# A change to a kernel

A Trainium2 kernel in raw Bass for eight cores. Each change is traced through the code before it is run; then its result is given, and at the end why.

## The inputs

From the reference program:

~~~python
D_MODEL = 1024
BATCH = 4
SEQ = 8192
DEPTH = 2
A_WIDTH = D_MODEL // 2
CONV_WIDTH = 3
B_WIDTH = D_MODEL // 2
POOL_WINDOWS = (2, 4, 8, 16)
B_GROUPS = len(POOL_WINDOWS)
B_GROUP_DIM = B_WIDTH // B_GROUPS
EVEN_IN = 4 * A_WIDTH + 2 * B_WIDTH
EVEN_MIX = A_WIDTH + B_WIDTH
C_WIDTH = D_MODEL
C_HEADS = 8
C_HEAD_DIM = C_WIDTH // C_HEADS
CHUNK = 128
ODD_IN = 3 * C_WIDTH
N_EVEN = (DEPTH + 1) // 2
N_ODD = DEPTH // 2
EPS = 1e-6
def setup_inputs(seed: int = 0) -> dict:
    key = jax.random.key(seed)
    ks = jax.random.split(key, 16)
    f32 = jnp.float32
    nrm = lambda k, shape, s: jax.random.normal(k, shape, f32) * s
    return {
        "x": nrm(ks[0], (BATCH, SEQ, D_MODEL), 1.0),
        "pre_norm": 1.0 + nrm(ks[1], (DEPTH, D_MODEL), 0.05),
        "post_norm": 1.0 + nrm(ks[2], (DEPTH, D_MODEL), 0.05),
        "even_w_in": nrm(ks[3], (N_EVEN, D_MODEL, EVEN_IN), D_MODEL ** -0.5),
        "even_conv_w": nrm(ks[4], (N_EVEN, CONV_WIDTH, A_WIDTH), CONV_WIDTH ** -0.5),
        "even_pool_w": nrm(ks[5], (N_EVEN, B_GROUPS, B_GROUP_DIM, B_GROUP_DIM), B_GROUP_DIM ** -0.5),
        "even_pool_scale": 1.0 + nrm(ks[6], (N_EVEN, B_WIDTH), 0.1),
        "even_w_out": nrm(ks[7], (N_EVEN, EVEN_MIX, D_MODEL), EVEN_MIX ** -0.5),
        "odd_w_in": nrm(ks[8], (N_ODD, D_MODEL, ODD_IN), D_MODEL ** -0.5),
        "odd_ln_g": 1.0 + nrm(ks[9], (N_ODD, C_WIDTH), 0.05),
        "odd_ln_b": nrm(ks[10], (N_ODD, C_WIDTH), 0.02),
        "odd_w_s": nrm(ks[11], (N_ODD, C_HEADS, CHUNK, CHUNK), CHUNK ** -0.5),
        "odd_b_s": 1.0 + nrm(ks[12], (N_ODD, C_HEADS, CHUNK), 0.1),
        "odd_w_out": nrm(ks[13], (N_ODD, C_WIDTH, D_MODEL), C_WIDTH ** -0.5),
    }
~~~

## The kernel

This version passes the check below.

~~~python
import numpy as np
import concourse.bass as bass
import concourse.mybir as mybir
from concourse.bass_utils import run_bass_kernel_spmd
from contextlib import ExitStack
F32 = mybir.dt.float32
BF16 = mybir.dt.bfloat16
AF = mybir.ActivationFunctionType
ALU = mybir.AluOpType
NCORES = 8
D = 1024
T = 256
NT = 16
HAL = 16
EPS = 1e-6
NA = 115
NA2 = 384
def _chunk_order(layer):
    if layer == 0:
        a = lambda j: [j, 8 + j, 4 + j, 12 + j]
        b = lambda j: [16 + j, 20 + j]
        return a(0) + a(1) + b(0) + b(1) + b(2) + b(3) + a(2) + a(3)
    o = list(range(8, 16))
    for h in range(8):
        o += [h, 16 + h]
    return o
def _permute_w_in(w, layer):
    cols = np.concatenate([np.arange(n * 128, (n + 1) * 128) for n in _chunk_order(layer)])
    return np.ascontiguousarray(w[:, cols])
def _blocks():
    sizes, rem = [], NT
    while rem > 0:
        g = 3 if (rem >= 3 and rem != 4) else 2 if rem >= 2 else 1
        sizes.append(g)
        rem -= g
    out, t0 = [], 0
    for g in sizes:
        for l in range(2):
            for ti in range(t0, t0 + g):
                out.append((ti, l))
        t0 += g
    return out
BLOCKS = _blocks()
def _order():
    st = [("pre", -1, 0), ("tr", -1, 0)]
    for k in (0, 1):
        st += [("pre", k, 0), ("pre", k, 1), ("tr", k, 0), ("tr", k, 1)]
    for kind, j in (("A", 0), ("A", 1), ("B", 0), ("B", 1), ("B", 2), ("B", 3), ("A", 2), ("A", 3)):
        st += [(kind, -1, j), (kind, 0, j), (kind, 1, j)]
    st += [("pre", 2, 0), ("pre", 2, 1), ("out", 0, 0), ("tr", 2, 0), ("out", 0, 1), ("tr", 2, 1)]
    for k in range(2, len(BLOCKS)):
        last = k + 1 == len(BLOCKS)
        if BLOCKS[k][1] == 0:
            groups = [(kind, k, j) for j in range(4) for kind in ("A", "B")]
        else:
            st += [("V", k, 0), ("V", k, 1)]
            groups = [("H", k, h) for h in range(8)]
        for g, group in enumerate(groups):
            st.append(group)
            if g == 0:
                st.append(("out", k - 1, 0))
            if g == 2:
                st.append(("out", k - 1, 1))
            if not last and g in (3, 4):
                st.append(("pre", k + 1, g - 3))
            if not last and g in (5, 6):
                st.append(("tr", k + 1, g - 5))
    n = len(BLOCKS) - 1
    return st + [("out", n, 0), ("out", n, 1)]
ORDER = _order()
def _numbered(kinds):
    return {s: n + 1 for n, s in enumerate(s for s in ORDER if s[0] in kinds)}
def build_nc():
    TOK = NT * T
    nc = bass.Bass("TRN2", target_bir_lowering=False, dynamic_dma_scratch_size=4096)
    dt = nc.dram_tensor
    x_d = dt("x", [TOK, D], F32, kind="ExternalInput").ap()
    xh_d = dt("xh", [HAL, D], F32, kind="ExternalInput").ap()
    cst_d = dt("cst", [128, NA], F32, kind="ExternalInput").ap()
    cst2_d = dt("cst2", [128, NA2], F32, kind="ExternalInput").ap()
    gpo_d = dt("gpo", [128, 2 * D], F32, kind="ExternalInput").ap()
    bsb_d = dt("bsb", [128, D], F32, kind="ExternalInput").ap()
    wst_d = dt("wst", [128, 8, 128], F32, kind="ExternalInput").ap()
    plw_d = dt("plw", [128, 4, 128], F32, kind="ExternalInput").ap()
    win_d = [dt(f"win{l}", [D, 3 * D], F32, kind="ExternalInput").ap() for l in range(2)]
    wout_d = [dt(f"wout{l}", [D, D], F32, kind="ExternalInput").ap() for l in range(2)]
    out_d = dt("out", [TOK, D], F32, kind="ExternalOutput").ap()
    es = ExitStack()
    with es:
        def sb(name, shape, dtype):
            return es.enter_context(nc.sbuf_tensor(name, shape, dtype))
        def ps(name, shape, dtype):
            return es.enter_context(nc.psum_tensor(name, shape, dtype))
        def sem(name):
            return es.enter_context(nc.semaphore(name))
        Win = [sb(f"Win{l}", [128, 8, 3 * D], BF16) for l in range(2)]
        Wout = [sb(f"Wout{l}", [128, 8, D], BF16) for l in range(2)]
        xres = [sb(f"xres{i}", [128, 2, D], F32) for i in range(3)]
        xs = [sb(f"xs{i}", [128, 2, D], BF16) for i in range(2)]
        hT = [sb(f"hT{i}", [128, 8, T], BF16) for i in range(2)]
        yT = [sb(f"yT{i}", [128, 8, T], BF16) for i in range(2)]
        hTh = sb("hTh", [128, 8, HAL], BF16)
        hbuf = [sb(f"hbuf{j}", [128, HAL + T], F32) for j in range(4)]
        xpbuf = [sb(f"xpbuf{j}", [128, HAL + T], F32) for j in range(4)]
        tmpa = [sb(f"tmpa{i}", [128, T], F32) for i in range(2)]
        tmps = [sb(f"tmps{i}", [128, T], F32) for i in range(2)]
        tmpc = [sb(f"tmpc{i}", [128, T], F32) for i in range(2)]
        tmph = [sb(f"tmph{i}", [128, T], F32) for i in range(2)]
        tmpv = [sb(f"tmpv{i}", [128, T], F32) for i in range(2)]
        tmpz = [sb(f"tmpz{i}", [128, T], F32) for i in range(2)]
        tmpw = [sb(f"tmpw{i}", [128, HAL + T], F32) for i in range(2)]
        tmpo = [sb(f"tmpo{i}", [128, T], F32) for i in range(2)]
        junk = [sb(f"junk{i}", [128, 512], BF16) for i in range(2)]
        pooled = sb("pooled", [128, T], BF16)
        cst = sb("cstA", [128, NA], F32)
        gpo = sb("gpo_sb", [128, 2, D], F32)
        cterm = sb("cterm", [128, 8, 128], F32)
        wsT = sb("wsT_bf", [128, 8, 128], BF16)
        plw = sb("plw_bf", [128, 4, 128], BF16)
        identb = sb("identb", [128, 128], BF16)
        small = sb("small", [128, 192], F32)
        psT = [ps(f"psT{i}", [128, D], BF16) for i in range(2)]
        psG = [ps(f"psG{i}", [128, 512], F32) for i in range(4)]
        psO = [ps(f"psO{i}", [128, 512], F32) for i in range(2)]
        s_cst, s_mask, s_ones, s_halo, s_bsb, s_wst, s_plw, s_gpo = [
            sem(n) for n in ("cst_in", "mask_in", "ones_in", "halo_in", "bsb_in", "wst_in", "plw_in", "gpo_in")]
        s_x = [sem(f"x_in{i}") for i in range(3)]
        s_st = [sem(f"stored{i}") for i in range(3)]
        s_w = [[sem(f"w{l}{g}_in") for g in range(4)] for l in range(2)]
        s_zero, s_rcnt, s_ident, s_masked, s_rows, s_cterm = [
            sem(n) for n in ("zeroed", "rcnt_done", "ident_done", "masked", "rowsums", "cterm_done")]
        p_tr, p_in0, p_in1, p_mix, p_v, p_sv, p_out = [
            sem(n) for n in ("pe_tr", "pe_in0", "pe_in1", "pe_mix", "pe_v", "pe_sv", "pe_out")]
        a_sq, a_xs, a_xa, a_za, a_xp, a_zp, a_vn0, a_vn1, a_zh, a_po = [
            sem(n) for n in ("act_sq", "act_xs", "act_xa", "act_za", "act_xp", "act_zp", "act_vn0", "act_vn1",
                             "act_zh", "act_po")]
        d_var, d_xs, d_hT, d_halo, d_h, d_g, d_c1, d_c2, d_xh, d_sum, d_pool, d_edge, d_yb, d_bn, d_agg, d_lnv, d_nm, \
            d_sv, d_uz, d_ps, d_pv, d_to = [
                sem(n) for n in ("dve_var", "dve_xs", "dve_hT", "dve_halo", "dve_h", "dve_g", "dve_c1", "dve_c2",
                                 "dve_xh", "dve_sum", "dve_pool", "dve_edge", "dve_yb", "dve_bn", "dve_agg",
                                 "dve_lnv", "dve_nm", "dve_sv", "dve_uz", "dve_ps", "dve_pv", "dve_to")]
        g_r, g_c0, g_ya, g_lr, g_yh, g_pr, g_add = [
            sem(n) for n in ("pool_r", "pool_c0", "pool_ya", "pool_lr", "pool_yh", "pool_pr", "pool_add")]
        block = es.enter_context(nc.Block())
        cwc = lambda j, k: cst[:, 16 + j * 3 + k:17 + j * 3 + k]
        pscl = lambda j: cst[:, 28 + j:29 + j]
        lngc = lambda h: cst[:, 32 + h:33 + h]
        lnbc = lambda h: cst[:, 40 + h:41 + h]
        neghalf = cst[:, 112:113]
        rcnt = lambda g: small[:, 128 + g * 16:144 + g * 16]
        identf = tmpa[0][:, 0:128]
        maskv = tmpa[0][:, 128:256]
        onesf = tmpa[1][:, 0:128]
        wstf = xres[2][:, 1, :].rearrange("p (h t) -> p h t", h=8)
        cpos = [{n: p for p, n in enumerate(_chunk_order(l))} for l in range(2)]
        slot = lambda k: max(k, 0) % 2
        xbuf = lambda k: 2 if k < 0 else BLOCKS[k][0] % 3
        c_ss = lambda k, tt: small[:, slot(k) * 56 + tt:slot(k) * 56 + tt + 1]
        c_var = lambda k, tt: small[:, slot(k) * 56 + 2 + tt:slot(k) * 56 + 3 + tt]
        c_r = lambda k, tt: small[:, slot(k) * 56 + 4 + tt:slot(k) * 56 + 5 + tt]
        c_po = lambda k, tt, i: small[:, slot(k) * 56 + 8 + tt * 4 + i:slot(k) * 56 + 9 + tt * 4 + i]
        c_ln = lambda k, tt, a, b: small[:, slot(k) * 56 + 16 + tt * 20 + a:slot(k) * 56 + 16 + tt * 20 + b]
        nPre, nTr, nA, nB, nV, nH, nOut = [_numbered((kind,)) for kind in ("pre", "tr", "A", "B", "V", "H", "out")]
        realA = {s: n + 1 for n, s in enumerate(s for s in ORDER if s[0] == "A" and s[1] >= 0)}
        realB = {s: n + 1 for n, s in enumerate(s for s in ORDER if s[0] == "B" and s[1] >= 0)}
        groups = [s for s in ORDER if s[0] in ("A", "B", "V", "H")]
        pair = {s: n % 2 for n, s in enumerate(groups)}
        full = [s for s in groups if s[1] >= 0]
        nIn0 = _numbered(("A", "B", "H"))
        nIn1 = {s: n + 1 for n, s in enumerate(s for s in full if s[0] != "V")}
        sums_upto, total = {}, 0
        for s in ORDER:
            if s[0] == "B" and s[1] >= 0:
                total += s[2] + 1
                sums_upto[s] = total
        block_of = {b: k for k, b in enumerate(BLOCKS)}
        prev_full = {}
        last_in_pair = {}
        for s in groups:
            prev_full[s] = last_in_pair.get((pair[s], 1))
            last_in_pair[(pair[s], 1)] = s if s[1] >= 0 else prev_full[s]
        prev_any = {s: groups[n - 2] if n >= 2 else None for n, s in enumerate(groups)}
        @block.sync
        def _(e):
            e.dma_start(out=cst[:, :], in_=cst_d[:, :]).then_inc(s_cst, 16)
            e.dma_start(out=tmpa[0][:, 0:256], in_=cst2_d[:, 0:256]).then_inc(s_mask, 16)
            e.dma_start(out=tmpa[1][:, 0:128], in_=cst2_d[:, 256:384]).then_inc(s_ones, 16)
            e.dma_start(out=xres[2][0:HAL, 0, :], in_=xh_d[:, :]).then_inc(s_halo, 16)
            def load(ti):
                src = x_d[ti * T:(ti + 1) * T, :].rearrange("(tt p) d -> p tt d", p=128)
                e.dma_start(out=xres[ti % 3][:, :, :], in_=src).then_inc(s_x[ti % 3], 16)
            load(0)
            load(1)
            e.dma_start(out=cterm[:, :, :], in_=bsb_d.rearrange("p (h t) -> p h t", h=8)).then_inc(s_bsb, 16)
            e.dma_start(out=wstf, in_=wst_d[:, :, :]).then_inc(s_wst, 16)
            e.dma_start(out=gpo[:, :, :], in_=gpo_d.rearrange("p (l d) -> p l d", l=2)).then_inc(s_gpo, 16)
            e.wait_ge(a_xs, nPre["pre", -1, 0])
            e.wait_ge(d_xs, nPre["pre", -1, 0])
            e.wait_ge(s_masked, 9)
            e.wait_ge(s_rows, 2)
            load(2)
            for s in ORDER:
                if s[0] == "out" and s[2] == 1 and BLOCKS[s[1]][1] == 1:
                    ti = BLOCKS[s[1]][0]
                    e.wait_ge(g_add, 4 * nOut[s])
                    dst = out_d[ti * T:(ti + 1) * T, :].rearrange("(tt p) d -> p tt d", p=128)
                    e.dma_start(out=dst, in_=xres[ti % 3][:, :, :]).then_inc(s_st[ti % 3], 16)
                    if ti + 3 < NT:
                        e.wait_ge(s_st[ti % 3], 16 * (ti // 3 + 1))
                        load(ti + 3)
            for b in range(3):
                e.wait_ge(s_st[b], 16 * len(range(b, NT, 3)))
        @block.tensor
        def _(e):
            def w_ready(l, p):
                e.wait_ge(s_w[l][p // 8], 32)
            def chunk(k, l, n, dst, signal=None, count=0):
                p = cpos[l][n]
                if k < 2 or BLOCKS[k] == (0, 1):
                    w_ready(l, p)
                for dk in range(8):
                    rhs = hTh[:, dk, :] if k < 0 else hT[slot(k)][:, dk, :]
                    i = e.matmul(out=dst, lhsT=Win[l][:, dk, p * 128:(p + 1) * 128], rhs=rhs,
                                 start=(dk == 0), stop=(dk == 7))
                if signal is not None:
                    i.then_inc(signal, 1)
            def bank0_free(s):
                q = prev_any[s]
                if q is None:
                    return
                if q[0] == "A":
                    e.wait_ge(d_h, nA[q])
                elif q[0] == "B":
                    e.wait_ge(a_xp, nB[q])
                elif q[0] == "V":
                    e.wait_ge(a_vn0, nV[q])
                else:
                    e.wait_ge(d_uz, nH[q])
            def bank1_free(s):
                q = prev_full[s]
                if q is None:
                    return
                if q[0] == "A":
                    e.wait_ge(d_g, realA[q])
                elif q[0] == "B":
                    e.wait_ge(d_yb, realB[q])
                elif q[0] == "V":
                    e.wait_ge(a_vn1, nV[q])
                else:
                    e.wait_ge(a_zh, nH[q])
            def mix(s):
                e.wait_ge(a_zp, realB[s])
                e.wait_ge(d_pool, realB[s])
                if s[1] == 0:
                    e.wait_ge(d_edge, s_edge[s])
                e.matmul(out=psG[2 * pair[s] + 1][:, 256:512], lhsT=plw[:, s[2], :], rhs=pooled[:, :],
                         start=True, stop=True).then_inc(p_mix, 1)
            s_edge = {("B", 0, j): n + 1 for n, j in enumerate(range(4))}
            e.wait_ge(s_ones, 16)
            e.wait_ge(s_masked, 8)
            for h in range(8):
                i = e.matmul(out=psG[h // 4][:, (h % 4) * 128:(h % 4 + 1) * 128], lhsT=onesf, rhs=wstf[:, h, :],
                             start=True, stop=True)
                if h % 4 == 3:
                    i.then_inc(s_rows, 1)
            e.wait_ge(s_ident, 1)
            e.wait_ge(s_plw, 16)
            pend = None
            for s in ORDER:
                kind, k, j = s
                l = 0 if k < 0 else BLOCKS[k][1]
                if kind == "tr":
                    rows = HAL if k < 0 else 128
                    xk = xs[slot(k)]
                    e.wait_ge(a_xs, nPre["pre", k, j])
                    e.wait_ge(d_xs, nPre["pre", k, j])
                    if nTr[s] > 2:
                        e.wait_ge(d_hT, nTr[s] - 1 if nTr[s] == 3 else nTr[s] - 2)
                    elif nTr[s] == 2:
                        e.wait_ge(d_hT, 1)
                    for dk in range(8):
                        i = e.transpose(out=psT[j][:, dk * 128:dk * 128 + rows],
                                        in_=xk[0:rows, j, dk * 128:(dk + 1) * 128],
                                        identity=identb[0:rows, 0:rows])
                    i.then_inc(p_tr, 1)
                elif kind in ("A", "B"):
                    g0, g1 = psG[2 * pair[s]], psG[2 * pair[s] + 1]
                    W = HAL if k < 0 else T
                    if s == groups[0]:
                        e.wait_ge(s_cterm, 8)
                    e.wait_ge(d_hT, nTr["tr", k, 0 if k < 0 else 1])
                    bank0_free(s)
                    if kind == "A":
                        chunk(k, l, j, g0[:, 0:W])
                        chunk(k, l, 8 + j, g0[:, 256:256 + W], p_in0, 1)
                        if k >= 0:
                            bank1_free(s)
                            chunk(k, l, 4 + j, g1[:, 0:W])
                            chunk(k, l, 12 + j, g1[:, 256:256 + W], p_in1, 1)
                    else:
                        chunk(k, l, 16 + j, g0[:, 0:W], p_in0, 1)
                        if k >= 0:
                            bank1_free(s)
                            chunk(k, l, 20 + j, g1[:, 0:W], p_in1, 1)
                    if pend is not None:
                        mix(pend)
                        pend = None
                    if kind == "B" and k >= 0:
                        pend = s
                elif kind == "V":
                    if pend is not None:
                        mix(pend)
                        pend = None
                    e.wait_ge(d_hT, nTr["tr", k, 1])
                    if k < 6:
                        w_ready(1, 0)
                    for eh in range(2):
                        bank0_free(s) if eh == 0 else bank1_free(s)
                        dst = psG[2 * pair[s] + eh]
                        for hh in range(2):
                            for dk in range(8):
                                c = eh * 512 + hh * 256
                                i = e.matmul(out=dst[:, hh * 256:(hh + 1) * 256],
                                             lhsT=hT[slot(k)][:, dk, j * 128:(j + 1) * 128],
                                             rhs=Win[1][:, dk, c:c + 256], start=(dk == 0), stop=(dk == 7))
                        i.then_inc(p_v, 1)
                elif kind == "H":
                    g0, g1 = psG[2 * pair[s]], psG[2 * pair[s] + 1]
                    bank0_free(s)
                    chunk(k, 1, j, g0[:, 0:T], p_in0, 1)
                    bank1_free(s)
                    chunk(k, 1, 16 + j, g1[:, 0:T], p_in1, 1)
                    e.wait_ge(a_vn0 if j < 4 else a_vn1, nV["V", k, 1])
                    for tt in range(2):
                        i = e.matmul(out=g0[:, 256 + tt * 128:384 + tt * 128],
                                     lhsT=xs[slot(k)][:, tt, j * 128:(j + 1) * 128], rhs=wsT[:, j, :],
                                     start=True, stop=True)
                    i.then_inc(p_sv, 1)
                elif kind == "out":
                    if pend is not None and pend[1] == k:
                        mix(pend)
                        pend = None
                    if nOut[s] > 1:
                        e.wait_ge(d_to, 4 * (nOut[s] - 1))
                    if l == 0:
                        e.wait_ge(g_ya, max(realA["A", k, i] for i in range(4)))
                        e.wait_ge(d_yb, max(realB["B", k, i] for i in range(4)))
                    else:
                        e.wait_ge(g_yh, nH["H", k, 7])
                    if k < 3 or BLOCKS[k] == (0, 1):
                        e.wait_ge(s_w[l][3], 32)
                    for eh in range(2):
                        for hh in range(2):
                            for ck in range(8):
                                c = eh * 512 + hh * 256
                                i = e.matmul(out=psO[eh][:, hh * 256:(hh + 1) * 256],
                                             lhsT=yT[slot(k)][:, ck, j * 128:(j + 1) * 128],
                                             rhs=Wout[l][:, ck, c:c + 256], start=(ck == 0), stop=(ck == 7))
                        i.then_inc(p_out, 1)
        @block.scalar
        def _(e):
            e.wait_ge(s_zero, 9)
            e.wait_ge(s_rcnt, 1)
            for s in ORDER:
                kind, k, j = s
                l = 0 if k < 0 else BLOCKS[k][1]
                if kind == "pre":
                    rows = HAL if k < 0 else 128
                    xk = xs[slot(k)]
                    x_in = xres[xbuf(k)]
                    if k < 0:
                        e.wait_ge(s_halo, 16)
                    elif l == 0:
                        ti = BLOCKS[k][0]
                        e.wait_ge(s_x[ti % 3], 16 * (ti // 3 + 1))
                    else:
                        e.wait_ge(g_add, 4 * nOut["out", block_of[BLOCKS[k][0], 0], j])
                    if k == 0:
                        e.wait_ge(p_tr, nTr["tr", -1, 0])
                    if k >= 2:
                        e.wait_ge(p_tr, nTr["tr", k - 2, j])
                        if BLOCKS[k - 2][1] == 1:
                            e.wait_ge(p_sv, nH["H", k - 2, 7])
                    e.activation(out=xk[0:rows, j, :], in_=x_in[0:rows, j, :], func=AF.Square,
                                 accum_out=c_ss(k, j)[0:rows, :]).then_inc(a_sq, 1)
                    e.wait_ge(g_r, nPre[s])
                    e.activation(out=xk[0:rows, j, 0:512], in_=x_in[0:rows, j, 0:512], func=AF.Copy,
                                 scale=c_r(k, j)[0:rows, :]).then_inc(a_xs, 1)
                elif kind == "A":
                    g0, g1 = psG[2 * pair[s]], psG[2 * pair[s] + 1]
                    W = HAL if k < 0 else T
                    b = nA[s] % 2
                    e.wait_ge(p_in0, nIn0[s])
                    if nA[s] == 1:
                        e.wait_ge(s_ident, 1)
                        e.wait_ge(s_masked, 9)
                    if nA[s] == 2:
                        e.wait_ge(s_rows, 2)
                    if nA[s] > 2:
                        e.wait_ge(d_h, nA[s] - 2)
                    e.activation(out=tmpa[1 - b][:, 0:W], in_=g0[:, 0:W], func=AF.Copy).then_inc(a_xa, 1)
                    if k >= 0:
                        b = realA[s] % 2
                        e.wait_ge(p_in1, nIn1[s])
                        if realA[s] > 2:
                            e.wait_ge(g_ya, realA[s] - 2)
                        e.activation(out=tmps[b][:, :], in_=g1[:, 256:512], func=AF.Silu).then_inc(a_za, 1)
                elif kind == "B":
                    g0, g1 = psG[2 * pair[s]], psG[2 * pair[s] + 1]
                    W = HAL if k < 0 else T
                    e.wait_ge(p_in0, nIn0[s])
                    e.wait_ge(d_xh, max([realB[q] for q in realB if q[2] == j and nB[q] <= nB[s]], default=0)) \
                        if k >= 0 else None
                    lo = T if k < 0 else HAL
                    e.activation(out=xpbuf[j][:, lo:lo + W] if k >= 0 else xpbuf[j][:, T:T + HAL], in_=g0[:, 0:W],
                                 func=AF.Copy).then_inc(a_xp, 1)
                    if k >= 0:
                        b = realB[s] % 2
                        e.wait_ge(p_in1, nIn1[s])
                        if realB[s] > 2:
                            e.wait_ge(d_yb, realB[s] - 2)
                        e.activation(out=tmpz[b][:, :], in_=g1[:, 0:T], func=AF.Silu).then_inc(a_zp, 1)
                elif kind == "V":
                    for eh in range(2):
                        e.wait_ge(d_nm, nV[s])
                        e.activation(out=xs[slot(k)][:, j, eh * 512:(eh + 1) * 512], in_=psG[2 * pair[s] + eh][:, :],
                                     func=AF.Identity, bias=c_ln(k, j, 16, 17),
                                     scale=c_ln(k, j, 15, 16)).then_inc(a_vn0 if eh == 0 else a_vn1, 1)
                elif kind == "H":
                    b = nH[s] % 2
                    e.wait_ge(p_in1, nIn1[s])
                    if nH[s] > 2:
                        e.wait_ge(g_yh, nH[s] - 2)
                    e.activation(out=tmph[b][:, :], in_=psG[2 * pair[s] + 1][:, 0:T],
                                 func=AF.Silu).then_inc(a_zh, 1)
                elif kind == "out":
                    for eh in range(2):
                        e.wait_ge(p_out, 2 * nOut[s] - 1 + eh)
                        if nOut[s] > 1:
                            e.wait_ge(a_po, 2 * nOut[s] - 3 + eh)
                        e.activation(out=junk[eh][:, :], in_=psO[eh][:, :], func=AF.Square,
                                     accum_out=c_po(k, j, eh)).then_inc(a_po, 1)
        @block.vector
        def _(e):
            def sum_count(s, n):
                return sums_upto[s] - s[2] - 1 + n
            e.wait_ge(s_cst, 16)
            e.wait_ge(s_zero, 1)
            e.reciprocal(out=small[:, 128:192], in_=cst[:, 48:112]).then_inc(s_rcnt, 1)
            e.wait_ge(s_mask, 16)
            e.tensor_copy(out=identb[:, :], in_=identf).then_inc(s_ident, 1)
            e.wait_ge(s_wst, 16)
            for h in range(8):
                e.tensor_tensor(out=wstf[:, h, :], in0=wstf[:, h, :], in1=maskv, op=ALU.mult).then_inc(s_masked, 1)
            e.wait_ge(s_masked, 8)
            e.tensor_copy(out=wsT[:, :, :], in_=wstf).then_inc(s_masked, 1)
            e.wait_ge(s_bsb, 16)
            for h in range(8):
                e.wait_ge(s_rows, 1 + h // 4)
                e.scalar_tensor_tensor(out=cterm[:, h, :], in0=psG[h // 4][:, (h % 4) * 128:(h % 4 + 1) * 128],
                                       scalar=lnbc(h), in1=cterm[:, h, :], op0=ALU.mult,
                                       op1=ALU.add).then_inc(s_cterm, 1)
            e.wait_ge(s_zero, 9)
            nCarry = {}
            carry = 0
            nEdge = 0
            pend = None
            def yb(s):
                b = realB[s] % 2
                e.wait_ge(p_mix, realB[s])
                e.scalar_tensor_tensor(out=yT[slot(s[1])][:, 4 + s[2], :], in0=psG[2 * pair[s] + 1][:, 256:512],
                                       scalar=pscl(s[2]), in1=tmpz[b][:, :], op0=ALU.mult,
                                       op1=ALU.mult).then_inc(d_yb, 1)
            for s in ORDER:
                kind, k, j = s
                l = 0 if k < 0 else BLOCKS[k][1]
                if pend is not None and (kind in ("A", "B", "V") or (kind == "out" and k == pend[1])):
                    yb(pend)
                    pend = None
                if kind == "pre":
                    rows = HAL if k < 0 else 128
                    e.wait_ge(a_sq, nPre[s])
                    e.tensor_scalar(out=c_var(k, j), in0=c_ss(k, j), scalar1=1.0 / D, scalar2=EPS, op0=ALU.mult,
                                    op1=ALU.add).then_inc(d_var, 1)
                    e.wait_ge(g_r, nPre[s])
                    e.tensor_scalar(out=xs[slot(k)][0:rows, j, 512:1024], in0=xres[xbuf(k)][0:rows, j, 512:1024],
                                    scalar1=c_r(k, j)[0:rows, :], scalar2=None, op0=ALU.mult).then_inc(d_xs, 1)
                elif kind == "tr":
                    rows = HAL if k < 0 else 128
                    dst = hTh[:, :, :] if k < 0 else hT[slot(k)][:, :, j * 128:j * 128 + rows]
                    e.wait_ge(p_tr, nTr[s])
                    e.tensor_tensor(out=dst, in0=psT[j][:, :].rearrange("p (k t) -> p k t", k=8)[:, :, 0:rows],
                                    in1=cst[:, l * 8:(l + 1) * 8].unsqueeze(2).to_broadcast([128, 8, rows]),
                                    op=ALU.mult).then_inc(d_hT, 1)
                elif kind == "A":
                    g0, g1 = psG[2 * pair[s]], psG[2 * pair[s] + 1]
                    if k < 0:
                        e.wait_ge(a_xa, nA[s])
                        e.tensor_tensor(out=hbuf[j][:, T:T + HAL], in0=g0[:, 256:256 + HAL],
                                        in1=tmpa[1 - nA[s] % 2][:, 0:HAL], op=ALU.mult).then_inc(d_h, 1)
                        continue
                    b = realA[s] % 2
                    last = max([realA[q] for q in realA if q[2] == j and realA[q] < realA[s]], default=0)
                    if last:
                        e.wait_ge(g_c0, last)
                        e.wait_ge(d_c2, last)
                    else:
                        e.wait_ge(d_h, nA["A", -1, j])
                    e.tensor_copy(out=hbuf[j][:, 0:HAL], in_=hbuf[j][:, T:T + HAL]).then_inc(d_halo, 1)
                    e.wait_ge(a_xa, nA[s])
                    e.wait_ge(d_halo, realA[s])
                    e.tensor_tensor(out=hbuf[j][:, HAL:HAL + T], in0=g0[:, 256:512], in1=tmpa[1 - nA[s] % 2][:, :],
                                    op=ALU.mult).then_inc(d_h, 1)
                    e.wait_ge(a_za, realA[s])
                    e.tensor_tensor(out=tmps[b][:, :], in0=g1[:, 0:T], in1=tmps[b][:, :],
                                    op=ALU.mult).then_inc(d_g, 1)
                    e.wait_ge(g_c0, realA[s])
                    e.wait_ge(d_h, nA[s])
                    e.scalar_tensor_tensor(out=tmpc[b][:, :], in0=hbuf[j][:, HAL - 1:HAL - 1 + T], scalar=cwc(j, 1),
                                           in1=tmpc[b][:, :], op0=ALU.mult, op1=ALU.add).then_inc(d_c1, 1)
                    e.wait_ge(d_c1, realA[s])
                    e.scalar_tensor_tensor(out=tmpc[b][:, :], in0=hbuf[j][:, HAL:HAL + T], scalar=cwc(j, 2),
                                           in1=tmpc[b][:, :], op0=ALU.mult, op1=ALU.add).then_inc(d_c2, 1)
                elif kind == "B":
                    if k < 0:
                        continue
                    w = 2 << j
                    if not any(q[2] == j and realB[q] < realB[s] for q in realB):
                        e.wait_ge(a_xp, nB["B", -1, j])
                    else:
                        last = max(realB[q] for q in realB if q[2] == j and realB[q] < realB[s])
                        e.wait_ge(d_pool, last)
                        if k == 1:
                            e.wait_ge(d_edge, 1 + [q for q in ORDER if q[0] == "B" and q[1] == 0].index(("B", 0, j)))
                    e.tensor_copy(out=xpbuf[j][:, 0:HAL], in_=xpbuf[j][:, T:T + HAL]).then_inc(d_xh, 1)
                    src, ws, n = xpbuf[j], 1, 0
                    e.wait_ge(d_xh, realB[s])
                    e.wait_ge(a_xp, nB[s])
                    if realB[s] > 1:
                        e.wait_ge(d_pool, realB[s] - 1)
                    if nEdge:
                        e.wait_ge(d_edge, nEdge)
                    while ws < w:
                        lo, hi = HAL - (w - 2 * ws), HAL + T
                        dst = tmpw[n % 2]
                        if n:
                            e.wait_ge(d_sum, sum_count(s, n))
                        e.tensor_tensor(out=dst[:, lo:hi], in0=src[:, lo:hi], in1=src[:, lo - ws:hi - ws],
                                        op=ALU.add).then_inc(d_sum, 1)
                        src, ws, n = dst, 2 * ws, n + 1
                    e.wait_ge(d_sum, sum_count(s, n))
                    if realB[s] > 1:
                        e.wait_ge(p_mix, realB[s] - 1)
                    e.scalar_tensor_tensor(out=pooled[:, :], in0=src[:, HAL:HAL + T], scalar=1.0 / w,
                                           in1=xpbuf[j][:, HAL:HAL + T], op0=ALU.mult,
                                           op1=ALU.subtract).then_inc(d_pool, 1)
                    if k == 0:
                        t16 = tmpo[0][:, j * 16:(j + 1) * 16]
                        e.tensor_tensor(out=t16, in0=src[:, HAL:2 * HAL], in1=rcnt(j), op=ALU.mult).then_inc(d_agg, 1)
                        e.wait_ge(d_agg, nEdge + 1)
                        e.wait_ge(d_pool, realB[s])
                        e.tensor_tensor(out=pooled[:, 0:HAL], in0=t16, in1=xpbuf[j][:, HAL:2 * HAL],
                                        op=ALU.subtract).then_inc(d_edge, 1)
                        nEdge += 1
                    pend = s
                elif kind == "V":
                    for eh in range(2):
                        e.wait_ge(p_v, 2 * nV[s] - 1 + eh)
                        e.bn_stats(out=c_ln(k, j, eh * 6, eh * 6 + 6), in_=psG[2 * pair[s] + eh][:, :]).then_inc(d_bn, 1)
                    e.wait_ge(d_bn, 2 * nV[s])
                    e.bn_aggr(out=c_ln(k, j, 12, 14), in_=c_ln(k, j, 0, 12)).then_inc(d_agg, 1)
                    e.wait_ge(d_agg, nEdge + nV[s])
                    e.tensor_scalar(out=c_ln(k, j, 14, 15), in0=c_ln(k, j, 13, 14), scalar1=1.0, scalar2=EPS,
                                    op0=ALU.mult, op1=ALU.add).then_inc(d_lnv, 1)
                    e.wait_ge(g_lr, nV[s])
                    e.scalar_tensor_tensor(out=c_ln(k, j, 16, 17), in0=c_ln(k, j, 12, 13), scalar=-1.0,
                                           in1=c_ln(k, j, 15, 16), op0=ALU.mult, op1=ALU.mult).then_inc(d_nm, 1)
                elif kind == "H":
                    g0 = psG[2 * pair[s]]
                    b = nH[s] % 2
                    e.wait_ge(p_sv, nH[s])
                    if nH[s] > 2:
                        e.wait_ge(g_yh, nH[s] - 2)
                    for tt in range(2):
                        e.scalar_tensor_tensor(out=tmpv[b][:, tt * 128:(tt + 1) * 128],
                                               in0=g0[:, 256 + tt * 128:384 + tt * 128], scalar=lngc(j),
                                               in1=cterm[:, j, :], op0=ALU.mult, op1=ALU.add).then_inc(d_sv, 1)
                    e.wait_ge(a_zh, nH[s])
                    e.tensor_tensor(out=tmph[b][:, :], in0=g0[:, 0:T], in1=tmph[b][:, :],
                                    op=ALU.mult).then_inc(d_uz, 1)
                elif kind == "out":
                    e.wait_ge(a_po, 2 * nOut[s])
                    e.tensor_tensor(out=c_po(k, j, 2), in0=c_po(k, j, 0), in1=c_po(k, j, 1),
                                    op=ALU.add).then_inc(d_ps, 1)
                    e.wait_ge(d_ps, nOut[s])
                    e.tensor_scalar(out=c_po(k, j, 2), in0=c_po(k, j, 2), scalar1=1.0 / D, scalar2=EPS, op0=ALU.mult,
                                    op1=ALU.add).then_inc(d_pv, 1)
                    e.wait_ge(g_pr, nOut[s])
                    if nOut[s] == 1:
                        e.wait_ge(s_gpo, 16)
                    for q in range(4):
                        n = 4 * (nOut[s] - 1) + q
                        if n >= 2:
                            e.wait_ge(g_add, n - 1)
                        e.scalar_tensor_tensor(out=tmpo[q % 2][:, :], in0=psO[q // 2][:, (q % 2) * 256:(q % 2 + 1) * 256],
                                               scalar=c_po(k, j, 3), in1=gpo[:, l, q * 256:(q + 1) * 256], op0=ALU.mult,
                                               op1=ALU.mult).then_inc(d_to, 1)
        @block.gpsimd
        def _(e):
            e.dma_start(out=plw[:, :, :], in_=plw_d[:, :, :]).then_inc(s_plw, 16)
            e.memset(ap=small[:, :], constant=0.0).then_inc(s_zero, 1)
            def load_w(l, g):
                for dk in (0, 4):
                    if g < 3:
                        e.dma_start(out=Win[l][:, dk:dk + 4, g * D:(g + 1) * D],
                                    in_=win_d[l][dk * 128:(dk + 4) * 128, g * D:(g + 1) * D].rearrange(
                                        "(k p) n -> p k n", p=128)).then_inc(s_w[l][g], 16)
                    else:
                        e.dma_start(out=Wout[l][:, dk:dk + 4, :],
                                    in_=wout_d[l][dk * 128:(dk + 4) * 128, :].rearrange(
                                        "(k p) n -> p k n", p=128)).then_inc(s_w[l][3], 16)
            load_w(0, 0)
            for j in range(4):
                e.memset(ap=hbuf[j][:, :], constant=0.0).then_inc(s_zero, 1)
                e.memset(ap=xpbuf[j][:, :], constant=0.0).then_inc(s_zero, 1)
            load_w(0, 1)
            load_w(0, 2)
            load_w(0, 3)
            e.wait_ge(s_cst, 16)
            pend = None
            second = [("A", 1, 0), ("A", 1, 1), ("B", 1, 0), ("B", 1, 1)]
            def ya(s):
                b = realA[s] % 2
                e.wait_ge(d_c2, realA[s])
                e.wait_ge(d_g, realA[s])
                if s[1] >= 2:
                    e.wait_ge(p_out, 2 * nOut["out", s[1] - 2, 1])
                e.tensor_tensor(out=yT[slot(s[1])][:, s[2], :], in0=tmpc[b][:, :], in1=tmps[b][:, :],
                                op=ALU.mult).then_inc(g_ya, 1)
            for s in ORDER:
                kind, k, j = s
                l = 0 if k < 0 else BLOCKS[k][1]
                if pend is not None and (kind in ("A", "B", "V") or (kind == "out" and k == pend[1])):
                    ya(pend)
                    pend = None
                if kind == "pre":
                    e.wait_ge(d_var, nPre[s])
                    e.tensor_tensor(out=c_r(k, j), in0=c_var(k, j), in1=neghalf, op=ALU.pow).then_inc(g_r, 1)
                elif kind == "A" and k >= 0:
                    b = realA[s] % 2
                    e.wait_ge(d_h, nA[s])
                    if realA[s] > 2:
                        e.wait_ge(g_ya, realA[s] - 2)
                    e.tensor_scalar(out=tmpc[b][:, :], in0=hbuf[j][:, HAL - 2:HAL - 2 + T], scalar1=cwc(j, 0),
                                    scalar2=0.0, op0=ALU.mult, op1=ALU.add).then_inc(g_c0, 1)
                    pend = s
                elif kind == "V":
                    e.wait_ge(d_lnv, nV[s])
                    e.tensor_tensor(out=c_ln(k, j, 15, 16), in0=c_ln(k, j, 14, 15), in1=neghalf,
                                    op=ALU.pow).then_inc(g_lr, 1)
                elif kind == "H":
                    b = nH[s] % 2
                    e.wait_ge(d_sv, 2 * nH[s])
                    e.wait_ge(d_uz, nH[s])
                    if k >= 2:
                        e.wait_ge(p_out, 2 * nOut["out", k - 2, 1])
                    e.tensor_tensor(out=yT[slot(k)][:, j, :], in0=tmpv[b][:, :], in1=tmph[b][:, :],
                                    op=ALU.mult).then_inc(g_yh, 1)
                elif kind == "out":
                    e.wait_ge(d_pv, nOut[s])
                    e.tensor_tensor(out=c_po(k, j, 3), in0=c_po(k, j, 2), in1=neghalf, op=ALU.pow).then_inc(g_pr, 1)
                    for q in range(4):
                        e.wait_ge(d_to, 4 * (nOut[s] - 1) + q + 1)
                        xq = xres[xbuf(k)][:, j, q * 256:(q + 1) * 256]
                        e.tensor_tensor(out=xq, in0=xq, in1=tmpo[q % 2][:, :], op=ALU.add).then_inc(g_add, 1)
                if s in second:
                    load_w(1, second.index(s))
    return nc
def _host_consts(core, pre_norm, post_norm, conv_w, pool_scale, ln_g, ln_b):
    c = np.zeros((128, NA), np.float32)
    for l in range(2):
        c[:, l * 8:(l + 1) * 8] = pre_norm[l].reshape(8, 128).T
    c[:, 16:28] = conv_w.reshape(3, 4, 128).transpose(2, 1, 0).reshape(128, 12)
    c[:, 28:32] = pool_scale.reshape(4, 128).T
    c[:, 32:40] = ln_g.reshape(8, 128).T
    c[:, 40:48] = ln_b.reshape(8, 128).T
    pos = np.arange(16)
    for g, w in enumerate((2, 4, 8, 16)):
        cnt = np.minimum(pos + 1, w) if core % 2 == 0 else np.full(16, w)
        c[:, 48 + g * 16:48 + (g + 1) * 16] = cnt.astype(np.float32)[None, :]
    c[:, 112:114] = -0.5
    return c
def _host_consts2():
    c = np.zeros((128, NA2), np.float32)
    c[:, 0:128] = np.eye(128, dtype=np.float32)
    s = np.arange(128)
    c[:, 128:256] = (s[:, None] <= s[None, :]).astype(np.float32)
    c[:, 256:384] = 1.0
    return c
_NC_CACHE = {}
def kernel(**inputs):
    a = {k: np.ascontiguousarray(np.asarray(v, dtype=np.float32)) for k, v in inputs.items()}
    xf = a["x"].reshape(-1, D)
    if "nc" not in _NC_CACHE:
        _NC_CACHE["nc"] = build_nc()
    nc = _NC_CACHE["nc"]
    TOK = NT * T
    gpo = np.ascontiguousarray(np.broadcast_to(a["post_norm"].reshape(1, 2 * D), (128, 2 * D)))
    bsb = np.ascontiguousarray(np.broadcast_to(a["odd_b_s"][0].reshape(1, D), (128, D)))
    wst = np.ascontiguousarray(a["odd_w_s"][0].transpose(2, 0, 1))
    plw = np.ascontiguousarray(a["even_pool_w"][0].transpose(1, 0, 2))
    win0p = _permute_w_in(a["even_w_in"][0], 0)
    win1p = _permute_w_in(a["odd_w_in"][0], 1)
    in_maps = []
    for c in range(NCORES):
        lo = c * TOK
        if c % 2 == 0:
            xh = np.zeros((HAL, D), np.float32)
        else:
            xh = np.ascontiguousarray(xf[lo - HAL:lo])
        in_maps.append({
            "x": np.ascontiguousarray(xf[lo:lo + TOK]),
            "xh": xh,
            "cst": _host_consts(c, a["pre_norm"], a["post_norm"], a["even_conv_w"][0], a["even_pool_scale"][0],
                                a["odd_ln_g"][0], a["odd_ln_b"][0]),
            "cst2": _host_consts2(),
            "gpo": gpo, "bsb": bsb, "wst": wst, "plw": plw,
            "win0": win0p, "win1": win1p,
            "wout0": a["even_w_out"][0], "wout1": a["odd_w_out"][0],
        })
    res = run_bass_kernel_spmd(nc, in_maps, core_ids=list(range(NCORES)))
    out = np.concatenate([np.asarray(r["out"]) for r in res.results], axis=0)
    return out.reshape(a["x"].shape).astype(np.float32)
~~~

## The check

Each version is built for the chip and then run in the instruction-level simulator with its race detector on. The run must end, and the outputs must be finite and agree with the reference within bounds. A version can fail by a data race, a semaphore race, a deadlock, NaN or inf, wrong values, a read of memory that it has not written, or a refusal by the build. The simulator fills memory that was never written with NaN and refuses most reads of bytes that still belong to an earlier tile. The race detector takes semaphore waits and drains, with what follows from them, as order. Queue order serves between TensorE's matmuls and transposes, except in the row-tile case below; on another engine it does not order a compute instruction's write after an earlier compute instruction's read, whatever the distance. It also counts as data races, when nothing orders them, two engines on one PSUM bank and 32-partition quadrant, reads included; two matmuls from different row tiles of one tiling mode into one bank and quadrant; and two Pool instructions in which different Q7 cores both read or both write the same 16 partitions, the cores being counted from each operand's start partition. A wait on an engine's compute instruction covers its earlier compute instructions. Most reads of SBUF or PSUM bytes last written under another tensor's name are refused, padding included.

## Change 1, to the kernel above

~~~diff
--- before.py
+++ after.py
@@ -255,6 +255,14 @@
                     e.wait_ge(d_edge, s_edge[s])
                 e.matmul(out=psG[2 * pair[s] + 1][:, 256:512], lhsT=plw[:, s[2], :], rhs=pooled[:, :],
                          start=True, stop=True).then_inc(p_mix, 1)
+            def spatial(s):
+                k, h = s[1], s[2]
+                e.wait_ge(a_vn0 if h < 4 else a_vn1, nV["V", k, 1])
+                for tt in range(2):
+                    i = e.matmul(out=psG[2 * pair[s]][:, 256 + tt * 128:384 + tt * 128],
+                                 lhsT=xs[slot(k)][:, tt, h * 128:(h + 1) * 128], rhs=wsT[:, h, :],
+                                 start=True, stop=True)
+                i.then_inc(p_sv, 1)
             s_edge = {("B", 0, j): n + 1 for n, j in enumerate(range(4))}
             e.wait_ge(s_ones, 16)
             e.wait_ge(s_masked, 8)
@@ -330,12 +338,10 @@
                     chunk(k, 1, j, g0[:, 0:T], p_in0, 1)
                     bank1_free(s)
                     chunk(k, 1, 16 + j, g1[:, 0:T], p_in1, 1)
-                    e.wait_ge(a_vn0 if j < 4 else a_vn1, nV["V", k, 1])
-                    for tt in range(2):
-                        i = e.matmul(out=g0[:, 256 + tt * 128:384 + tt * 128],
-                                     lhsT=xs[slot(k)][:, tt, j * 128:(j + 1) * 128], rhs=wsT[:, j, :],
-                                     start=True, stop=True)
-                    i.then_inc(p_sv, 1)
+                    if j > 0:
+                        spatial(("H", k, j - 1))
+                    if j == 7:
+                        spatial(s)
                 elif kind == "out":
                     if pend is not None and pend[1] == k:
                         mix(pend)
@@ -471,12 +477,25 @@
                 e.scalar_tensor_tensor(out=yT[slot(s[1])][:, 4 + s[2], :], in0=psG[2 * pair[s] + 1][:, 256:512],
                                        scalar=pscl(s[2]), in1=tmpz[b][:, :], op0=ALU.mult,
                                        op1=ALU.mult).then_inc(d_yb, 1)
+            def conv(s):
+                b, j = realA[s] % 2, s[2]
+                e.wait_ge(g_c0, realA[s])
+                e.wait_ge(d_h, nA[s])
+                e.scalar_tensor_tensor(out=tmpc[b][:, :], in0=hbuf[j][:, HAL - 1:HAL - 1 + T], scalar=cwc(j, 1),
+                                       in1=tmpc[b][:, :], op0=ALU.mult, op1=ALU.add).then_inc(d_c1, 1)
+                e.wait_ge(d_c1, realA[s])
+                e.scalar_tensor_tensor(out=tmpc[b][:, :], in0=hbuf[j][:, HAL:HAL + T], scalar=cwc(j, 2),
+                                       in1=tmpc[b][:, :], op0=ALU.mult, op1=ALU.add).then_inc(d_c2, 1)
+            conv_of = None
             for s in ORDER:
                 kind, k, j = s
                 l = 0 if k < 0 else BLOCKS[k][1]
                 if pend is not None and (kind in ("A", "B", "V") or (kind == "out" and k == pend[1])):
                     yb(pend)
                     pend = None
+                if conv_of is not None and (kind == "V" or (kind == "out" and k == conv_of[1])):
+                    conv(conv_of)
+                    conv_of = None
                 if kind == "pre":
                     rows = HAL if k < 0 else 128
                     e.wait_ge(a_sq, nPre[s])
@@ -514,13 +533,9 @@
                     e.wait_ge(a_za, realA[s])
                     e.tensor_tensor(out=tmps[b][:, :], in0=g1[:, 0:T], in1=tmps[b][:, :],
                                     op=ALU.mult).then_inc(d_g, 1)
-                    e.wait_ge(g_c0, realA[s])
-                    e.wait_ge(d_h, nA[s])
-                    e.scalar_tensor_tensor(out=tmpc[b][:, :], in0=hbuf[j][:, HAL - 1:HAL - 1 + T], scalar=cwc(j, 1),
-                                           in1=tmpc[b][:, :], op0=ALU.mult, op1=ALU.add).then_inc(d_c1, 1)
-                    e.wait_ge(d_c1, realA[s])
-                    e.scalar_tensor_tensor(out=tmpc[b][:, :], in0=hbuf[j][:, HAL:HAL + T], scalar=cwc(j, 2),
-                                           in1=tmpc[b][:, :], op0=ALU.mult, op1=ALU.add).then_inc(d_c2, 1)
+                    if conv_of is not None:
+                        conv(conv_of)
+                    conv_of = s
                 elif kind == "B":
                     if k < 0:
                         continue
@@ -562,6 +577,9 @@
                         e.tensor_tensor(out=pooled[:, 0:HAL], in0=t16, in1=xpbuf[j][:, HAL:2 * HAL],
                                         op=ALU.subtract).then_inc(d_edge, 1)
                         nEdge += 1
+                    if conv_of is not None:
+                        conv(conv_of)
+                        conv_of = None
                     pend = s
                 elif kind == "V":
                     for eh in range(2):
@@ -640,7 +658,7 @@
             for s in ORDER:
                 kind, k, j = s
                 l = 0 if k < 0 else BLOCKS[k][1]
-                if pend is not None and (kind in ("A", "B", "V") or (kind == "out" and k == pend[1])):
+                if pend is not None and (kind in ("B", "V") or (kind == "out" and k == pend[1])):
                     ya(pend)
                     pend = None
                 if kind == "pre":
@@ -653,6 +671,8 @@
                         e.wait_ge(g_ya, realA[s] - 2)
                     e.tensor_scalar(out=tmpc[b][:, :], in0=hbuf[j][:, HAL - 2:HAL - 2 + T], scalar1=cwc(j, 0),
                                     scalar2=0.0, op0=ALU.mult, op1=ALU.add).then_inc(g_c0, 1)
+                    if pend is not None:
+                        ya(pend)
                     pend = s
                 elif kind == "V":
                     e.wait_ge(d_lnv, nV[s])
~~~

### Trace

1. The hunks, in diff order:
- PE, new `spatial(s)`: waits `a_vn0`/`a_vn1`, two matmuls into columns 256:512 of `psG[2 * pair[s]]`, increments `p_sv`.
- PE, `H` branch: the inline spatial matmuls go. `spatial(("H", k, j - 1))` runs after the two chunks of H j, and `spatial(s)` at j == 7.
- DVE, new `conv(s)`: waits `g_c0`, `d_h`, `d_c1`; writes `tmpc[b]` twice; increments `d_c1`, `d_c2`. `conv_of = None` starts the state.
- DVE, loop head: `conv(conv_of)` at V, or at `out` of the same block.
- DVE, `A` branch: the inline conv is replaced by the conv of the previous A, then `conv_of = s`.
- DVE, `B` branch: the pending conv is issued after pooling.
- Pool, loop head: "A" leaves the kinds that flush `ya(pend)`.
- Pool, `A` branch: `ya(pend)` is issued after the new A's `g_c0` instruction.

2. PE spatial, slots and banks. An H block has groups V0, V1, H0..H7 with alternating pairs. H0 fills its g0 columns 0:256 and g1; `out(k-1,0)` follows; H1 fills the other pair; then `spatial(H0)` writes g0 columns 256:512 of H0's pair. Question: can another engine be in that bank? DVE reads g0 of H0 only after `e.wait_ge(p_sv, nH[s])`. ACT in H reads g1 only. The earlier user, V0, was released by `bank0_free` through `a_vn0` before H0's chunk, which is ahead on PE. The chunk's columns and the spatial columns are disjoint; the second `start=True` clears bits, not data, as the Trainium skill's PSUM page states, and the chunk's accumulation is already finished. No fault here.

3. PE spatial, order and counts. `p_sv` rises in the order H0, H1, ..., H6 (inside j == 7), H7, so `nH` still numbers it. Could PE block on its own later spatial? H2 needs `d_uz` of H0, which needs `p_sv` of H0, issued in the H1 step: ahead. H7 needs `d_uz` of H5, whose spatial is issued in H6. `out(k-1,0)` sits between H0 and H1 and waits `d_to` of the previous `out`, ahead of H0 on DVE, plus `g_ya`/`d_yb` or `g_yh` of block k-1, also ahead of H0. `out(k-1,1)`, after H2, waits the `d_to` of `out(k-1,0)`; DVE reaches that after H0, needing `p_sv` of H0, issued in H1. `tr(k+1,0)`, after H5, needs `d_xs` of the `pre` after H3 on DVE; `spatial(H3)` was issued in H4. No cycle among these.

4. PE spatial, operand life. `xs[slot(k)]` is overwritten by `pre` of block k+2, where ACT waits `p_sv` at `nH["H", k - 2, 7]`. DVE's half follows by `a_sq`, `d_var`, `g_r`. `wsT` was written before `s_cterm` reached 8, which PE waited for at the first group. Closed.

5. The deferred conv on the first trips. `_order` gives, for A with j = 0: `("A",-1,0)`, `("A",0,0)`, `("A",1,0)`, then the same for j = 1. `realA` counts only k >= 0: A(0,0) = 1, A(1,0) = 2, A(0,1) = 3, A(1,1) = 4.

DVE at A(-1,0): multiplies into `hbuf[0][:, T:T + HAL]`, increments `d_h` to 1, and takes `continue`.

DVE at A(0,0): `last` is the default 0, so the wait is `d_h` >= `nA["A",-1,0]` = 1. The halo copy, the product (`d_h` to 2) and the gate (`d_g` to 1) are issued. `conv_of` is None, so no conv runs, and `conv_of = s` keeps A(0,0). `d_c2` remains 0.

6. DVE at A(1,0). The loop head flushes `conv_of` only under `kind == "V" or (kind == "out" and k == conv_of[1])`; the kind is "A", so nothing is issued. The branch computes `last = max([realA[q] for q in realA if q[2] == j and realA[q] < realA[s]], default=0)`. With j = 0 and realA[s] = 2 the list is [1], so last = 1. The following lines are
`e.wait_ge(g_c0, last)`
`e.wait_ge(d_c2, last)`
and they stand before the halo copy. `g_c0` >= 1 is met: Pool issues c0 for A(0,0) after `d_h` >= 2.

Question: who raises `d_c2` to 1? Its only increment is the second instruction in `conv`. The callers are the loop head (V, `out`), the A branch after `d_g`, and the end of the B branch. For A(0,0), the first caller reached is the A branch of A(1,0), below this wait on the same DVE queue. DVE thus waits for an instruction behind itself; the Trainium skill's PSUM page states that VectorE's queue is strict FIFO, so that instruction cannot come forward. No other engine increments `d_c2`.

7. Could an intervening step flush A(0,0) first? Between A(0,0) and A(1,0) `ORDER` has nothing: the loop adds `(kind, -1, j), (kind, 0, j), (kind, 1, j)` in direct succession. The wait is unmet on every schedule.

8. The rest of the stall. Pool at A(1,0) waits `d_h` >= `nA` = 3, which DVE never issues. ACT can write `tmpa` for A(1,0), and PE continues until A(1,1), whose `bank0_free` looks two groups back to A(-1,1) and needs its `d_h`; PE halts there. Sync waits on `g_add`. The run cannot end.

9. Later places, briefly. In steady blocks the order is A j, B j, A j+1, so conv runs at the end of B j and the next `d_c2` wait for the same j falls a block later; that part would be met. Pool's reuse of `tmpc` waits `g_ya` >= realA - 2: A number 3 needs ya of number 1, which is issued in the A step of number 2, ahead. DVE's in-place `tmps` product follows `a_za`, which has the `g_ya` wait behind it. Among the early groups the same self-wait recurs at A(1,1), with last = 3.

10. Forecast by rank. The self-wait on `d_c2` at A(1,0) is certain on every schedule and comes very early. The accesses ahead of it keep the original waits, and steps 2 to 4 found no race in the other rearrangement. The expected first failure is a deadlock on VectorE, with PE, Pool, ACT and sync stalled behind it.

Verdict before the run: it deadlocks (chance of passing: 2 in 100).

### Result

The version deadlocked.

~~~text
DeadlockException: Deadlock detected!
simulate(): machine quiescent with 5 timeline(s) still parked — deadlock:
  Core 0: DVE waits for an instruction of its own.
  Core 0: DVE is stuck at I-12822 (EventSemaphore, just before kernel.py:528): dve_c2 (Sem152) is 0 and must be >= 1. DVE I-12833 (TensorScalarPtr, kernel.py:487) would add 1, but comes 11 instructions after this wait, on the same engine; 63 more instructions would add to it.
  Core 0: PL is stuck at I-16935 (EventSemaphore, just before kernel.py:672): dve_h (Sem149) is 2 and must be >= 3. DVE I-12826 (TensorTensor, kernel.py:531) would add 1, but comes 4 instructions after I-12822, where DVE is stuck; 65 more instructions would add to it.
  Core 0: SP is stuck at I-60 (EventSemaphore, just before kernel.py:207): pool_add (Sem173) is 0 and must be >= 32. PL I-16991 (TensorTensor, kernel.py:695) would add 1, but comes 56 instructions after I-16935, where PL is stuck; 255 more instructions would add to it.
  Core 0: ACT is stuck at I-10758 (EventSemaphore, just before kernel.py:407): pe_in0 (Sem129) is 4 and must be >= 5. PE I-323 (Matmult, kernel.py:223) would add 1, but comes 18 instructions after I-305, where PE is stuck; 259 more instructions would add to it.
  Core 0: PE is stuck at I-305 (EventSemaphore, just before kernel.py:223): dve_h (Sem149) is 2 and must be >= 3. DVE I-12826 (TensorTensor, kernel.py:531) would add 1, but comes 4 instructions after I-12822, where DVE is stuck; 65 more instructions would add to it.
~~~

## Trying a fix

Step 6 found this fault. DVE's wait at I-12822, `dve_c2` 0 against 1, is `e.wait_ge(d_c2, last)` at A(1,0); I-12833 is the second instruction of `conv(A(0,0))`, 11 later. A repair must issue a pending conv of the same j before that wait, including at A(1,1), A(1,2) and A(1,3).

~~~diff
--- before.py
+++ after.py
@@ -521,4 +521,7 @@
                     b = realA[s] % 2
                     last = max([realA[q] for q in realA if q[2] == j and realA[q] < realA[s]], default=0)
+                    if conv_of is not None and conv_of[2] == j:
+                        conv(conv_of)
+                        conv_of = None
                     if last:
                         e.wait_ge(g_c0, last)
~~~

The flushed conv needs `g_c0` and `d_h` of its own A, both issued ahead, and then raises `d_c2` to `last`. Convs keep the order of `realA`. Pool's `ya` for the first A waits behind its next c0, which needs only the product after this flush. The last conv before B is issued in B(0, j) without help from Pool. The remaining risk is a hidden race in the spatial rearrangement, but its bank and operand waits appear complete. Chance of passing: 93 in 100.

The patched version passed the check.

The run confirms the flush and the `spatial` waits for the checker; the patched version was not run on a chip. It cures the fault and gives up deferring only the convs of `("A", 0, j)` past the next A's gate product; every other deferral stays. "without help from Pool" is false: `conv` waits for Pool's `g_c0`, already ahead, and of the B(0, j) steps only B(0,0) issues a pending conv. No other place needs mending.

## Why change 1 failed

The deciding rule is in the code and a skill page: a wait whose count only its own engine raises needs enough of those increments ahead of it on that queue, and the Trainium skill's PSUM page calls VectorE's queue strict FIFO. The wait line also stands in the passing kernel, where the conv of A(0,0) was issued inline, ahead of A(1,0). A chip would hang too (not run).

The trace in hindsight. Steps 5 to 7 decided it. Step 8 is false in "PE continues until A(1,1)". The groups run A(-1,0), A(0,0), A(1,0), A(-1,1), A(0,1). Two groups before A(0,1) is A(1,0), whose `nA` is 3, so PE halts at A(0,1) on `d_h` >= 3. The message shows that value, and `pe_in0` at 4 fits. The recurrence that step 9 named at A(1,1) is absent from the patched version, since the added test matches j = 1 there. The pass of that version bears out, for the checker, steps 2 to 4 on `spatial`, which the deadlock alone left open.

To carry over. When an instruction that raises a semaphore is deferred to a later step on the same engine, check every wait between the old place and the new one that needs its count, directly or through another engine, including steps where the order puts two uses of the same index next to each other.
